# A change to a kernel

A Trainium2 kernel in Tile for eight cores. Each change is traced through the code before it is run; then its result is given, and at the end why.

## The inputs

From the reference program:

~~~python
D_MODEL = 1024
BATCH = 1
SEQ = 512
DEPTH = 1
GRID_W = 64
CTX_LEN = 256
ATTN_HEADS = 8
ATTN_KV_HEADS = 2
ATTN_GROUP = ATTN_HEADS // ATTN_KV_HEADS
ATTN_HEAD_DIM = 64
WINDOW = 128
ATTN_BLOCK = 128
ROPE_BASE = 10000.0
DN_HEADS = 4
DN_HEAD_DIM = 128
DN_CONV = 5
DN_CHUNK = 64
ATTN_Q_W = ATTN_HEADS * ATTN_HEAD_DIM
ATTN_KV_W = ATTN_KV_HEADS * ATTN_HEAD_DIM
DN_W = DN_HEADS * DN_HEAD_DIM
MIX_W = ATTN_Q_W + DN_W
D_IN = ATTN_Q_W + 2 * ATTN_KV_W + 4 * DN_W + 4 * DN_HEADS
IN_SPLITS = (ATTN_Q_W, ATTN_Q_W + ATTN_KV_W, ATTN_Q_W + 2 * ATTN_KV_W,
             ATTN_Q_W + 2 * ATTN_KV_W + 3 * DN_W, ATTN_Q_W + 2 * ATTN_KV_W + 4 * DN_W)
PEER_HEADS = 8
PEER_N_KEYS = 128
PEER_EXPERTS = PEER_N_KEYS ** 2
PEER_KEY_HALF = 128
PEER_TOPK = 16
PEER_BLOCK = 128
DEEPNORM_ALPHA = (2 * DEPTH) ** 0.25
DEEPNORM_BETA = (8 * DEPTH) ** -0.25
LN_EPS = 1e-6
NEG_INF = -1e30
kernel_name = "hybrid_swa_gdn_peer_dit_layer"
_drawn_inputs = setup_float32
def setup_float32(seed: int = 0) -> dict:
    key = jax.random.key(0)
    ks = jax.random.split(key, 22)
    d = D_MODEL
    def nrm(k, shape, s):
        return jax.random.normal(k, shape, jnp.float32) * s
    dt = jnp.exp(jax.random.uniform(ks[9], (DEPTH, 2, DN_HEADS), jnp.float32,
                                    minval=math.log(1e-3), maxval=math.log(1e-1)))
    return {
        "x": nrm(ks[0], (BATCH, SEQ, d), 1.0),
        "c": nrm(ks[1], (BATCH, d), 1.0),
        "ctx": nrm(ks[2], (BATCH, CTX_LEN, d), 1.0),
        "c_ctx": nrm(ks[3], (d,), 1.0),
        "w_ada": nrm(ks[4], (DEPTH, d, 6 * d), d ** -0.5),
        "b_ada": nrm(ks[5], (DEPTH, 6 * d), 0.02),
        "w_in": nrm(ks[6], (DEPTH, d, D_IN), d ** -0.5),
        "conv_w": nrm(ks[7], (DEPTH, DN_CONV, 3 * DN_W), DN_CONV ** -0.5),
        "a_log": jnp.log(jax.random.uniform(ks[8], (DEPTH, 2, DN_HEADS), jnp.float32,
                                            minval=1.0, maxval=16.0)),
        "dt_bias": dt + jnp.log(-jnp.expm1(-dt)),
        "sink": nrm(ks[10], (DEPTH, ATTN_HEADS), 0.5),
        "dn_norm_w": 1.0 + nrm(ks[11], (DEPTH, DN_HEAD_DIM), 0.02),
        "w_out": nrm(ks[12], (DEPTH, MIX_W, d), MIX_W ** -0.5 * DEEPNORM_BETA),
        "ln1_g": 1.0 + nrm(ks[13], (DEPTH, d), 0.02),
        "ln1_b": nrm(ks[14], (DEPTH, d), 0.02),
        "peer_wq": nrm(ks[15], (DEPTH, d, PEER_HEADS * 2 * PEER_KEY_HALF), d ** -0.5),
        "peer_sub_keys": nrm(ks[16], (DEPTH, 2, PEER_N_KEYS, PEER_KEY_HALF), PEER_KEY_HALF ** -0.5),
        "peer_u": nrm(ks[17], (DEPTH, PEER_EXPERTS, d), d ** -0.5),
        "peer_v": nrm(ks[18], (DEPTH, PEER_EXPERTS, d), DEEPNORM_BETA),
        "ln2_g": 1.0 + nrm(ks[19], (DEPTH, d), 0.02),
        "ln2_b": nrm(ks[20], (DEPTH, d), 0.02),
    }
def setup_float32(seed=0):
    import zlib
    import numpy as np
    out = dict(_drawn_inputs(seed))
    spreads = {}
    factors = {'sink': 8.0, 'dn_norm_w': 4.209, 'ln2_g': 2.84, 'ln2_b': 2.949}
    for name, (base, spread) in spreads.items():
        noise = np.random.default_rng([zlib.crc32(name.encode()), seed]).standard_normal(out[name].shape)
        drawn = base * np.exp(spread * noise) if base else spread * noise
        out[name] = jnp.asarray(drawn.astype(out[name].dtype))
    for name, factor in factors.items():
        out[name] = (out[name] * factor).astype(out[name].dtype)
    return out
def setup_inputs():
    return {k: jnp.asarray(v).astype(jnp.bfloat16) for k, v in setup_float32(0).items()}
~~~

## The kernel

This version passes the check below. Parts that the changes do not touch are left out, as marked.

~~~python
import numpy as np
import concourse.bass as bass
from concourse import mybir
ACT = mybir.ActivationFunctionType
ALU = mybir.AluOpType
AX = mybir.AxisListType
F32 = mybir.dt.float32
BF = mybir.dt.bfloat16
FH = mybir.dt.float16
I32 = mybir.dt.int32
G8 = [list(range(8))]
NU = 0
ALPHA = 2.0 ** 0.25
EPS = 1e-6
NEG = -1e30
CAND = [(0, 1, 16), (1, 1, 8), (2, 1, 5), (3, 1, 4), (4, 1, 3), (5, 3, 2), (8, 8, 1)]
NC_ = sum(n * m for _, n, m in CAND)
def input_shard_spec():
    e8 = ("core_a", "core_b", "hbm")
    return {
        "peer_u": (None, e8, None),
        "peer_v": (None, e8, None),
        "peer_wq": (None, None, e8),
        "sink": (None, e8),
        "a_log": (None, "hbm", ("core_a", "core_b")),
        "dt_bias": (None, "hbm", ("core_a", "core_b")),
    }
def _tables():
# ... lines 29 to 86 left out
    ii[:, :256] = np.tile(np.arange(128), 2)[None]
# ... lines 88 to 90 left out
def kernel(tc, ins, outs):
    import ml_dtypes
    nc = tc.nc
    T = _tables()
    out = outs[0]
    V, S, P, PE, SY = nc.vector, nc.scalar, nc.gpsimd, nc.tensor, nc.sync
# ... lines 97 to 106 left out
    def coll(o, i, stream=None, **kw):
        red = "reduce" in kw
        with tc.collective(replica_groups=G8, shared_outs=[o], shared_ins=[i] if red else [], sems=1, stream=stream) as cc:
            (recv,) = cc.sems
            inc = cc.remote_dma_broadcast_einops(o, i, remote_sem=recv, **kw)
            cc.wait_inc(recv, inc, acquire=[o], acquire_for_writing=[i] if red else [])
    cp = tc.alloc_tile_pool(name="cp", bufs=1)
    fp = tc.alloc_tile_pool(name="fp", bufs=1)
    up = tc.alloc_tile_pool(name="up", bufs=5)
    e1 = tc.alloc_tile_pool(name="e1", bufs=1)
    ps = tc.alloc_tile_pool(name="ps", bufs=4, space=bass.MemoryType.PSUM)
    psu = tc.alloc_tile_pool(name="psu", bufs=1, space=bass.MemoryType.PSUM)
    psa = tc.alloc_tile_pool(name="psa", bufs=1, space=bass.MemoryType.PSUM)
    ps2 = tc.alloc_tile_pool(name="ps2", bufs=1, space=bass.MemoryType.PSUM)
    def bank(shape, dt=F32, name="bk"):
        return ps.tile(shape, dt, tag="bk", name=name)
    def abank(shape, dt=F32):
        return psa.tile(shape, dt, tag="ab", name="ab")
    ubt = psu.tile([128, 1024], BF, name="ub")
    def ubank(shape, dt=F32):
        v = ubt[:]
        if dt != BF:
            v = v.bitcast(dt)
        a, b = shape[1:]
        return v[:, 0:a * b].rearrange("p (a b) -> p a b", b=b)
    S.preload_act_table_set("natural_log_exp_and_others")
    vrows = fp.tile([64, 128], BF, name="vrows")
    crows = fp.tile([16, 128], BF, name="crows")
    SY.dma_start(out=crows[0:8, :], in_=ins["c"][0].rearrange("(a p) -> a p", p=128))
    SY.dma_start(out=crows[8:16, :], in_=ins["c_ctx"][:].rearrange("(a p) -> a p", p=128))
    vid = fp.tile([64, 64], BF, name="vid")
    V.memset(vrows[0:32, :], 0.0)
    SY.dma_start(out=vid[:], in_=dr["vid"][bass.ds(dirv, 1)].rearrange("o a b -> (o a) b"))
    badar = fp.tile([1, 6, 128], BF, name="badar")
    S.dma_start(out=badar[:], in_=ins["b_ada"][:].rearrange("o (g n) -> o g n", g=6)[:, :, bass.ds(pid * 128, 128)])
    wad = e1.tile([128, 2, 8, 128], BF, name="wad")
    wada_v = ins["w_ada"][0].rearrange("(kt p) (g n) -> p g kt n", p=128, g=6)
    def load_wad(g, e):
        e.dma_start(out=wad[:, g], in_=wada_v[:, g, :, bass.ds(pid * 128, 128)])
    pdir = cp.tile([128, 3, 128], FH, name="pdir")
    x_sb = e1.tile([128, 6, 1024], BF, name="x_sb")
    for t in range(2):
        P.dma_start(out=x_sb[:, 4 + t], in_=ins["ctx"][0][bass.ds((t + dirv * (1 - 2 * t)) * 128, 128), :])
# ... lines 150 to 154 left out
    P.dma_start(out=pdir[:], in_=dr["pd"][bass.ds(dirv, 1)].rearrange("o a b c -> (o a) b c"))
    small = cp.tile([128, 3], BF, name="small")
    for s in range(3):
        P.dma_start(out=vrows[49 + s:64:3, :], in_=ins["conv_w"][0][:, bass.ds(head * 128 + 512 * s, 128)])
    P.dma_start(out=small[:, 0:1], in_=ins["a_log"][0].to_broadcast([128, 1]))
    P.dma_start(out=small[:, 1:2], in_=ins["dt_bias"][0].to_broadcast([128, 1]))
    P.dma_start(out=small[:, 2:3], in_=ins["sink"][:].to_broadcast([128, 1]))
    P.dma_start(out=vrows[48:49, :], in_=ins["dn_norm_w"][:])
    mb = cp.tile([128, 6, 128], BF, name="mb")
    SY.dma_start(out=mb[:], in_=dr["mb"][:])
    mh = cp.tile([128, 14, 128], FH, name="mh")
    c32 = cp.tile([128, 5, 128], F32, name="c32")
    w_in = ins["w_in"][0].rearrange("(kt p) n -> p kt n", p=128)
    wg = fp.tile([128, 8, 3, 128], BF, name="wg")
    wt = fp.tile([128, 8, 146], BF, name="wt")
# ... lines 170 to 178 left out
    wA = fp.tile([128, 8, 128], BF, name="wA")
# ... lines 180 to 183 left out
    rope = fp.tile([128, 2, 512], FH, name="rope")
    SY.dma_start(out=rope[:], in_=dr["rope"][bass.ds(dirv, 1)].rearrange("o a b c -> (o a) b c"))
    xown = fp.tile([64, 1024], BF, name="xown")
    SY.dma_start(out=xown[:], in_=ins["x"][0][bass.ds(pid * 64, 64), :])
    wad2p = []
    for g in (2, 4):
        wt_ = up.tile([128, 2, 8, 128], BF, tag="ur", name="wad2")
# ... lines 191 to 193 left out
    w_out = fp.tile([128, 8, 1024], BF, name="w_out")
    SY.dma_start(out=w_out[:], in_=ins["w_out"][0].rearrange("(f p) d -> p f d", p=128))
    wq = fp.tile([128, 8, 256], BF, name="wq")
    SY.dma_start(out=wq[:], in_=ins["peer_wq"][0].rearrange("(kt p) n -> p kt n", p=128))
    keys = fp.tile([128, 2, 128], BF, name="keys")
    SY.dma_start(out=keys[:], in_=ins["peer_sub_keys"][0].rearrange("x k d -> k x d"))
    ii = cp.tile([128, 512], I32, name="ii")
    SY.dma_start(out=ii[:], in_=dr["ii"][:])
    u_raw = []
    def load_u(q, dst):
        SY.dma_start(out=dst, in_=ins["peer_u"][0][q * 256:(q + 1) * 256, :].rearrange("(t p) d -> p t d", p=128))
        u_raw.append(dst)
    for q in range(3):
        load_u(q, up.tile([128, 2, 1024], BF, tag="ur", name="ur")[:])
    idb = mb[:, 0]
    oneb = mb[:, 1]
    idh = mh[:, 0]
    tri, blk, one32, id32 = c32[:, 0], c32[:, 1], c32[:, 2], c32[:, 3]
    cst = cp.tile([128, 4], F32, name="cst")
# ... lines 213 to 218 left out
    cv = fp.tile([128, 16], F32, name="cv")
    V.tensor_copy(out=cv[:], in_=vps0[:])
    sc_e = fp.tile([128, 16], F32, name="sc_e")
# ... lines 222 to 224 left out
    scv = fp.tile([128, 16], FH, name="scv")
    V.tensor_mul(scv[:], sc_e[:], cv[:])
    scv2 = scv[:].rearrange("p (c k) -> p k c", c=2)
    one_r = fp.tile([1, 2], BF, name="one_r")
    V.memset(one_r[:], 1.0)
    def ada(gs, name):
        ap_ = bank([128, 8, 2])
        for n, g in enumerate(gs):
            PE.matmul(ap_[:, n, :], lhsT=badar[:, g, :], rhs=one_r[:], start=True, stop=False)
            for k in range(8):
                PE.matmul(ap_[:, n, :], lhsT=wad[:, g, k, :], rhs=scv2[:, k, :], start=False, stop=(k == 7))
        a = fp.tile([128, len(gs), 2], F32, name="ada" + name)
        V.tensor_copy(out=a[:, 0], in_=ap_[:, 0, :])
        V.tensor_scalar_add(a[:, 1], ap_[:, 1, :], 1.0)
        return a
    a1 = ada([0, 1], "1")
    ag1 = cp.tile([128, 8, 4], F32, name="ag1")
    coll(ag1[:], a1[:].rearrange("p g c -> p (g c)"), repeat="R p f -> S p R f")
    st = fp.tile([128, 6, 2, 6], F32, name="st")
    mv = fp.tile([128, 6, 2], F32, name="mv")
    rs = fp.tile([128, 6], F32, name="rs")
    nmr = fp.tile([128, 2], F32, name="nmr")
    xh = e1.tile([128, 6, 1024], FH, name="xh")
# ... lines 248 to 261 left out
    hT = fp.tile([128, 8, 768], FH, name="hT", tag="hT")
    ptc = ps2.tile([128, 8, 256], FH, tag="lg", name="ptc")
# ... lines 264 to 280 left out
    vec = cp.tile([128, 64], F32, name="vec")
    V.tensor_copy(out=vec[:], in_=vps[:])
    V.tensor_copy(out=wt[:, :, 128:129], in_=wt[:, :, bass.ds(pid // 2 + dirv * 4 + 130, 1)])
    V.tensor_copy(out=wt[:, :, 129:130], in_=wt[:, :, bass.ds(pid // 2 + dirv * 4 + 138, 1)])
    dg = fp.tile([128, 15, 128], BF, name="dg")
    for j in [x * 3 + y for y in (1, 0, 2) for x in range(5)]:
        P.tensor_scalar(dg[:, j, :], idb, vec[:, 49 + j:50 + j], None, op0=ALU.mult)
    cin = fp.tile([128, 3, 776], FH, name="cin", tag="big1")
    for lo, hi in ((0, 2), (514, 518), (774, 776)):
        P.memset(cin[:, :, lo:hi], 0.0)
    tokp = fp.tile([128, 6, 130], F32, name="tokp")
    act3 = fp.tile([128, 3, 768], FH, name="act3")
    def mm8(o, l, r):
        for k in range(8):
            PE.matmul(o, lhsT=l(k), rhs=r(k), start=(k == 0), stop=(k == 7))
# ... lines 296 to 298 left out
        V.tensor_copy(out=tokp[:, t], in_=tp[:])
    ET = mybir.EngineType
    act_order = tc.manual_schedule(engines={ET.Activation})
    act_order.__enter__()
    gt_ = fp.tile([128, 9, 6], F32, name="gt_")
# ... lines 304 to 306 left out
    def softplus(o, x, sgn):
        V.scalar_tensor_tensor(nab, x, -1.0, x, op0=ALU.mult, op1=ALU.min)
        S.activation(nab, nab, ACT.Exp)
        S.activation(nab, nab, ACT.Ln, bias=cst[:, 3:4])
        V.tensor_scalar(o, x, sgn, 0.0, op0=ALU.mult, op1=ALU.max)
        V.tensor_add(o, o, nab)
    softplus(gg, spa, 1.0)
    na = fp.tile([128, 1], F32, name="na")
# ... lines 315 to 317 left out
    S.activation(beta, lnb, ACT.Exp, scale=-1.0)
    fcnt = [0]
    def fbank():
        if fcnt[0] < 4:
            fcnt[0] += 1
            return bank([128, 512])[:]
        fcnt[0] += 1
        return ps3.tile([128, 512], F32, tag="fx", name="fx")[:]
    ps2.release()
    ps3 = tc.alloc_tile_pool(name="ps3", bufs=2, space=bass.MemoryType.PSUM, reuse_waits="tile")
    def proj(s, lo, n, eng):
        pc = fbank()
        mm8(pc[:, 0:n], lambda k: wg[:, k, s, :], lambda k: hT[:, k, lo:lo + n])
        c0 = 518 if lo == 512 else 2
        (eng.copy if eng is S else eng.tensor_copy)(cin[:, s, c0:c0 + n], pc[:, 0:n])
    proj(1, 512, 256, V)
    proj(1, 0, 512, V)
    gm = fp.tile([128, 6, 2], F32, name="gm")
    V.memset(gm[:], 0.0)
    V.tensor_copy(out=gm[0:64, :, 0], in_=gg[0:64])
    V.tensor_copy(out=gm[64:128, :, 1], in_=gg[64:128])
# ... lines 339 to 342 left out
    V.tensor_copy(out=gam, in_=gps[:, 0:6])
    gps2 = fp.tile([128, 12], F32, name="gps2")
    V.tensor_copy(out=gps2[:], in_=gps[:, 12:24])
    gtot = fp.tile([128, 12], F32, name="gtot")
    V.tensor_sub(egl, gps[:, 6:12], gam)
    e1.release()
    e2 = tc.alloc_tile_pool(name="e2", bufs=1, reuse_waits="tile")
# ... lines 350 to 352 left out
    sq = e2.tile([128, 2, 768], BF, name="sq")
    def conv(s, o0, i0, n, tb=lambda x: x):
        pc = fbank()
        for j in range(5):
            PE.matmul(pc[:, 0:n], lhsT=dg[:, j * 3 + s, :], rhs=cin[:, s, i0 + j:i0 + j + n], start=(j == 0), stop=(j == 4))
        tb(S.activation(act3[:, s, o0:o0 + n], pc[:, 0:n], ACT.Silu))
        if s != 2:
            V.tensor_mul(sq[:, s, o0:o0 + n], act3[:, s, o0:o0 + n], act3[:, s, o0:o0 + n])
# ... lines 361 to 364 left out
    def tb(i):
        if last[0] is not None:
            tc.add_manual_dep(i.ins, last[0], mybir.DependencyInfo(mybir.DependencyClass.NoSync, mybir.DependencyReason.DATA), reason="act table order")
        last[0] = i.ins.name
        return i
    az = fp.tile([128, 4, 128], FH, name="az")
# ... lines 371 to 374 left out
    def bc(ap, n):
        return ap.unsqueeze(1).to_broadcast([128, n, 128])
    wqT = fp.tile([128, 2, 1024], BF, name="wqT", tag="big1")
    keyT = fp.tile([128, 2, 128], BF, name="keyT")
    M_ = cp.tile([128, 8, 256], FH, name="M_")
    uT = cp.tile([128, 16, 8, 128], BF, name="uT")
    qkr = e2.tile([128, 768], FH, name="qkr")
    klo = e2.tile([64, 768], FH, name="klo")
    rt = e2.tile([128, 2, 512], FH, name="rt")
    qk0 = e2.tile([128, 512], FH, name="qk0")
    am = fp.tile([128, 4, 6], F32, name="am")
    sk32 = fp.tile([128, 1], F32, name="sk32")
    pex = e2.tile([128, 2, 640], FH, name="pex")
    pT_ = e2.tile([128, 2, 5, 128], FH, name="pT_")
    V.tensor_copy(out=sk32[:], in_=small[:, 2:3])
    ut_ = {}
    def f_keys():
        ut_["p"] = ubank([128, 2, 128], BF)
        for x in range(2):
            PE.transpose(ut_["p"][:, x], keys[:, x], idb)
    def f_keys_e():
        S.copy(keyT[:], ut_["p"])
    def f_wq(x):
        ut_["p"] = ubank([128, 8, 128], BF)
        for k in range(8):
            PE.transpose(ut_["p"][:, k], wq[:, k, x * 128:(x + 1) * 128], idb)
    def f_wq_e(x):
        pw = ut_["p"]
        S.copy(wqT[:, x, 0:512], pw[:, 0:4].rearrange("p a b -> p (a b)"))
        V.tensor_copy(out=wqT[:, x, 512:1024], in_=pw[:, 4:8].rearrange("p a b -> p (a b)"))
    def f_M(d2, u):
        ut_["m", d2] = u.bitcast(F32).rearrange("p (a b) -> p a b", b=128)
        for i in range(2):
            for x in range(2):
                PE.matmul(ut_["m", d2][:, 2 * i + x], lhsT=wqT[:, x, tsl(2 * d2 + i)], rhs=keyT[:, x], start=True, stop=True)
    def f_M_e(d2):
        S.copy(M_[:, 2 * d2:2 * d2 + 2], ut_["m", d2].rearrange("p (i x) k -> p i (x k)", x=2))
    ubs = [ubt[:]]
    def f_u(et):
        ut_[et] = ubs[et % len(ubs)].rearrange("p (a b) -> p a b", b=128)
        for dt in range(8):
            PE.transpose(ut_[et][:, dt], u_raw[et // 2][:, et % 2, tsl(dt)], idb)
    def f_u_e(et, eng=None):
        if eng is None:
            eng = (V, S)[et % 2]
        (S.copy if eng is S else V.tensor_copy)(uT[:, et], ut_[et])
    at_ = {}
    def a_mm(w):
        at_["p"] = abank([128, 512])
        if w == 2:
            mm8(at_["p"][:, 0:256], lambda k: wA[:, k, :], lambda k: hT[:, k, 512:768])
        elif w == 0:
            mm8(at_["p"][:], lambda k: wA[:, k, :], lambda k: hT[:, k, 0:512])
        else:
            PE.matmul(at_["p"][:], lhsT=mh[:, 13], rhs=qk0[:], start=True, stop=True)
    def a_ev(w):
        if w == 2:
            S.copy(qkr[64:128, 512:768], at_["p"][64:128, 0:256])
            kl = ps2.tile([128, 1024], F32, tag="lg", name="lg")
            for lo, hi in ((512, 768), (0, 512)):
                PE.matmul(kl[0:64, lo:hi], lhsT=mh[64:128, 10, 0:64], rhs=qkr[64:128, lo:hi], start=True, stop=True)
            S.copy(klo[:, 512:768], kl[0:64, 512:768])
            S.copy(klo[:, 0:512], kl[0:64, 0:512])
        elif w == 0:
            S.copy(qk0[:], at_["p"][:])
            P.tensor_tensor(rt[:, 0], qk0[:], rope[:, 0], op=ALU.mult)
        else:
            V.tensor_tensor(rt[:, 1], at_["p"][:], rope[:, 1], op=ALU.mult)
            V.tensor_tensor(qkr[:, 0:512], rt[:, 0], rt[:, 1], op=ALU.add)
    def blks(b):
        return [x for x in (b - 1, b, b + 1) if 0 <= x < 4]
    def a_lg(b):
        at_["lg"] = lg = ps2.tile([128, 1024], F32, tag="lg", name="lg")
        off = 512 - 128 * len(blks(b))
        for n, kb in enumerate(blks(b)):
            o0 = off + 128 * n
            PE.matmul(lg[:, o0:o0 + 128], lhsT=qkr[0:64, tsl(b)], rhs=klo[:, tsl(kb)], start=True, stop=(kb == b))
            if kb != b:
                PE.matmul(lg[:, o0:o0 + 128], lhsT=idb, rhs=mb[:, 4 if kb < b else 5], start=False, stop=True)
        PE.matmul(lg[:, 512:768], lhsT=qkr[0:64, tsl(b)], rhs=klo[:, 512:768], start=True, stop=True)
    def a_sm(b):
        off = 512 - 128 * len(blks(b))
        L = at_["lg"][:, off:768]
        V.reduce_max(am[:, b, 0:1], L, axis=AX.X)
        V.tensor_scalar(am[:, b, 1:2], am[:, b, 0:1], 0.125, sk32[:], op0=ALU.mult, op1=ALU.max)
        V.tensor_scalar_mul(am[:, b, 2:3], am[:, b, 1:2], -1.0)
        tb(S.activation(pex[:, b % 2, 0:768 - off], L, ACT.Exp, scale=0.125, bias=am[:, b, 2:3], accum_out=am[:, b, 3:4]))
        tb(S.activation(am[:, b, 4:5], sk32[:], ACT.Exp, bias=am[:, b, 2:3]))
    def a_tr(b):
        at_["pp"] = pp = abank([128, 5, 128], FH)
        nb = len(blks(b)) + 2
        for i in range(nb):
            PE.transpose(pp[:, i], pex[:, b % 2, i * 128:(i + 1) * 128], idh)
    def a_pt(b):
        pp = at_["pp"]
        nb = len(blks(b)) + 2
        V.tensor_add(am[:, b, 5:6], am[:, b, 3:4], am[:, b, 4:5])
        V.reciprocal(am[:, b, 5:6], am[:, b, 5:6])
        V.tensor_copy(out=pT_[:, b % 2, 0:nb], in_=pp[:, 0:nb])
    def a_av(b):
        at_["pav"] = pav = abank([128, 64])
        nb = len(blks(b)) + 2
        for i, kb in enumerate(blks(b) + [4, 5]):
            PE.matmul(pav[:], lhsT=pT_[:, b % 2, i], rhs=vat[:, kb], start=(i == 0), stop=(i == nb - 1))
    def a_az(b):
        V.tensor_scalar(az[:, b, 0:64], at_["pav"][:], am[:, b, 5:6], None, op0=ALU.mult)
    rbs, snds = {}, {}
    def x_flip(g):
        src = (o_, az)[g]
        at_["pf"] = pf = abank([128, 512])
        for b in range(4):
            PE.matmul(pf[:, tsl(b)], lhsT=src[:, b], rhs=pdir[:, 1], start=True, stop=False)
            PE.matmul(pf[:, tsl(b)], lhsT=src[:, 3 - b], rhs=pdir[:, 2], start=False, stop=True)
    def x_send(g):
        pf = at_["pf"]
        snds[g] = e2.tile([128, 8, 64], FH, name="snd%d" % g)
        (S.copy if g else V.tensor_copy)(snds[g][:], pf[:].rearrange("p (s j) -> p s j", s=8))
        rbs[g] = e2.tile([128, 8, 64], FH, name="rb%d" % g)
        coll(rbs[g][:], snds[g][:], stream=None if g else "b", rearrange="R p S f -> S p R f")
    def K1():
        ubk["k"] = pk = abank([128, 6, 128], FH)
        for t in (4, 5, 0, 1, 2, 3):
            PE.transpose(pk[:, t], kn[:, tsl(t)], idh)
    def K3():
        ubk["v"] = pv = ubank([128, 6, 128], FH)
        for t in (4, 5, 0, 1, 2, 3):
            PE.transpose(pv[:, t], act3[:, 2, tsl(t)], idh)
    def K1e():
        for t in (4, 5, 0, 1, 2, 3):
            S.mul(kbg[:, t], ubk["k"][:, t], bexp[:, t:t + 1])
    def K2e():
        for t in (4, 5, 0, 1, 2, 3):
            S.mul(kd[:, t], ubk["k"][:, t], kfac[:, t:t + 1])
    def K3e():
        V.tensor_tensor(vb[:], ubk["v"], beta.unsqueeze(2).to_broadcast([128, 6, 128]), op=ALU.mult)
    ubk = {}
    qA, qU = [], []
    pend = []
    def goT():
        if qU:
            pend.append(qU.pop(0))
            f_u(pend[-1])
    def goE(eng=None):
        if pend:
            f_u_e(pend.pop(0), eng)
    def goU(eng=None):
        goT()
        goE(eng)
    nln = fp.tile([128, 12], F32, name="nln")
    rln = fp.tile([128, 12], F32, name="rln")
    def norm(s, tb=lambda x: x):
        n0, nt = (0, 6) if s == 1 else (6, 4)
        pn = bank([128, 8])
        for t in range(nt):
            PE.matmul(pn[:, t:t + 1], lhsT=sq[:, s, t * 128:(t + 1) * 128], rhs=oneb[:, 0:1], start=True, stop=True)
        tb(S.activation(nln[:, n0:n0 + nt], pn[:, 0:nt], ACT.Ln, bias=cst[:, 0:1]))
        V.tensor_scalar(rln[:, n0:n0 + nt], nln[:, n0:n0 + nt], -0.5, 0.0 if s == 1 else float(np.log(128.0 ** -0.5)), op0=ALU.mult, op1=ALU.add)
# ... lines 532 to 534 left out
    colk = fp.tile([128, 6], F32, name="colk")
    colu = fp.tile([128, 4], F32, name="colu")
    bl = fp.tile([128, 6], F32, name="bl")
    ngam = fp.tile([128, 4], F32, name="ngam")
    V.tensor_sub(colk[:], gam, rk)
    ckh = fp.tile([128, 2, 6], FH, name="ckh")
    cuh = fp.tile([128, 2, 4], FH, name="cuh")
    V.tensor_copy(out=ckh[:, 0], in_=colk[:])
    V.tensor_tensor(ckh[:, 1], colk[:], ckh[:, 0], op=ALU.subtract)
    V.tensor_sub(bl[:], gam, lnb)
    V.tensor_add(bl[:], bl[:], rk)
    V.tensor_add(egl, egl, rk)
    V.tensor_sub(ngam[:], rk[:, 0:4], gam[:, 0:4])
    def qnorm():
        norm(0, tb)
        V.tensor_add(colu[:], gam[:, 0:4], rq)
        V.tensor_copy(out=cuh[:, 0], in_=colu[:])
        V.tensor_tensor(cuh[:, 1], colu[:], cuh[:, 0], op=ALU.subtract)
    decL = e2.tile([128, 6, 128], FH, name="decL")
    decU = e2.tile([128, 4, 128], FH, name="decU")
    egr = e2.tile([128, 512], FH, name="egr")
    Am = e2.tile([128, 6, 128], FH, name="Am")
    U = e2.tile([128, 6, 128], FH, name="U")
    Tm = e2.tile([128, 6, 128], FH, name="Tm")
    Xm = e2.tile([128, 6, 128], FH, name="Xm")
    qkT = e2.tile([128, 4, 128], FH, name="qkT")
    kbg = e2.tile([128, 6, 128], FH, name="kbg")
    kd = e2.tile([128, 6, 128], FH, name="kd")
    vb = e2.tile([128, 6, 128], FH, name="vb")
    pkks = {}
    for n, g in enumerate(prs):
        pl = bank([128, 2, 128])
        for i, t in enumerate(range(g.start, g.stop)):
            for y in range(2):
                PE.matmul(pl[:, i], lhsT=ckh[:, y, t:t + 1].to_broadcast([128, 128]), rhs=idh, start=(y == 0), stop=False)
            PE.matmul(pl[:, i], lhsT=idb, rhs=mb[:, 3], start=False, stop=True)
        for i, t in enumerate(range(g.start, g.stop)):
# ... lines 572 to 580 left out
    for n, g in enumerate(prs):
        pat = bank([128, 2, 128], FH)
        for i, t in enumerate(range(g.start, g.stop)):
            PE.transpose(pat[:, i], Am[:, t], idh)
        V.tensor_tensor(Tm[:, g], Am[:, g], bc(mh[:, 7], 2), op=ALU.mult)
        V.tensor_tensor(U[:, g], pat[:], bc(mh[:, 1], 2), op=ALU.mult)
        V.tensor_tensor(U[:, g], U[:, g], bc(idh, 2), op=ALU.add)
        V.tensor_tensor(Tm[:, g], Tm[:, g], bc(idh, 2), op=ALU.add)
    gtI = e2.tile([128, 12, 128], FH, name="gtI")
    MT = gtI
    P.tensor_tensor(gtI[:], idh.unsqueeze(1).to_broadcast([128, 12, 128]), gtot[:].unsqueeze(2).to_broadcast([128, 12, 128]), op=ALU.mult)
    vat = e2.tile([128, 6, 64], FH, name="vat")
    P.tensor_copy(out=vat[:], in_=tokp[:, :, 0:64])
    def ada_b():
        ap_ = abank([1, 512])
        for n in range(2):
            PE.matmul(ap_[:, n * 256:n * 256 + 256], lhsT=one_r[:, 0:1], rhs=badar[:, 2 + 2 * n:4 + 2 * n, :].rearrange("p a b -> p (a b)"), start=True, stop=False)
            for k in range(8):
                PE.matmul(ap_[:, n * 256:n * 256 + 256], lhsT=scv2[:, k, 0:1], rhs=wad2p[n][:, :, k, :], start=False, stop=(k == 7))
        S.copy(arow[:], ap_[:])
        at_["ada"] = ap_ = abank([128, 8, 2])
        for n in range(4):
            PE.matmul(ap_[:, n, 0:1], lhsT=arow[:, n, :], rhs=one_f[:], start=True, stop=True)
    def ada_e():
        a2c = fp.tile([128, 4], F32, name="a2c")
        V.tensor_copy(out=a2c[:], in_=at_["ada"][:, 0:4, 0])
        V.tensor_scalar_add(a2c[:, 2:3], a2c[:, 2:3], 1.0)
        coll(ag2[:], a2c[:], stream="b", repeat="R p f -> S p R f")
    ag2 = cp.tile([128, 8, 4], F32, name="ag2")
    arow = fp.tile([1, 4, 128], F32, name="arow")
    one_f = fp.tile([1, 1], F32, name="one_f")
    P.memset(one_f[:], 1.0)
    order.__exit__(None, None, None)
    def attn(b):
        a_lg(b)
        a_sm(b)
        a_tr(b)
        a_pt(b)
        a_av(b)
        a_az(b)
    def level(l):
# ... lines 622 to 627 left out
        for n, g in enumerate(prs):
            pU = bank([128, 4, 128])
            pUT.append(pU)
            for i, t in enumerate(range(g.start, g.stop)):
                PE.matmul(pU[:, i], lhsT=idh, rhs=U[:, t], start=True, stop=False)
                PE.matmul(pU[:, i], lhsT=Tm[:, t], rhs=Xm[:, t], start=False, stop=True)
            if l < 4:
                for i, t in enumerate(range(g.start, g.stop)):
                    PE.matmul(pU[:, 2 + i], lhsT=Xm[:, t], rhs=Tm[:, t], start=True, stop=True)
            S.copy(U[:, g], pUT[n][:, 0:2])
            if l < 4:
                V.tensor_tensor(Tm[:, g], Tm[:, g], pUT[n][:, 2:4], op=ALU.add)
# ... lines 640 to 653 left out
    ps2 = tc.alloc_tile_pool(name="ps2b", bufs=1, space=bass.MemoryType.PSUM, reuse_waits="tile")
# ... lines 655 to 662 left out
    xT = e2.tile([128, 8, 64], F32, name="xT")
# ... lines 664 to 667 left out
    ur3 = fp.tile([128, 3, 2, 1024], BF, name="ur3", tag="hT")
# ... lines 669 to 676 left out
    f_keys_e()
    f_wq(0)
    f_wq_e(0)
    u_ = e2.tile([128, 6, 128], FH, name="u_")
    w_ = e2.tile([128, 6, 128], FH, name="w_")
    wT = e2.tile([128, 4, 128], FH, name="wT")
    St = e2.tile([128, 12, 128], FH, name="St")
    order_c = [8, 9, 10, 11] + list(range(8))
    def uw(g):
        pw_ = bank([128, 4, 128])
        for i, t in enumerate(range(g.start, g.stop)):
            PE.matmul(pw_[:, i], lhsT=U[:, t], rhs=kbg[:, t], start=True, stop=True)
            PE.matmul(pw_[:, 2 + i], lhsT=U[:, t], rhs=vb[:, t], start=True, stop=True)
        S.copy(w_[:, g], pw_[:, 0:2])
        V.tensor_copy(out=u_[:, g], in_=pw_[:, 2:4])
    def mt(g):
        t0 = g.start
        for h in range(2):
            pm = bank([128, 2, 128])
            for i in range(2):
                PE.matmul(pm[:, i], lhsT=w_[hs2[h], t0 + i], rhs=kd[hs2[h], t0 + i], start=True, stop=True)
            V.tensor_tensor(MT[:, 2 * t0 + h:2 * t0 + 4:2], gtI[:, 2 * t0 + h:2 * t0 + 4:2], pm[:], op=ALU.subtract)
    def chain(n):
        c = order_c[n]
        t, h = c // 2, c % 2
        pS = ubank([128, 1, 128])[:, 0]
        PE.matmul(pS, lhsT=kd[hs2[h], t], rhs=u_[hs2[h], t], start=True, stop=(n == 0))
        if n > 0:
            PE.matmul(pS, lhsT=MT[:, c], rhs=St[:, c], start=False, stop=True)
        V.tensor_copy(out=St[:, order_c[n + 1]], in_=pS)
    qd = e2.tile([128, 512], FH, name="qd")
    vn = e2.tile([128, 4, 128], FH, name="vn")
    o_ = e2.tile([128, 4, 128], FH, name="o_")
    St2 = St[:].rearrange("p (t h) e -> p t h e", h=2)
    hold = {}
    def o_pre(k):
        if k == 0:
            hold["pwt"] = pwt = bank([128, 4, 128])
            for t in range(4):
                PE.matmul(pwt[:, t], lhsT=kbg[:, t], rhs=U[:, t], start=True, stop=True)
            S.copy(wT[:], pwt[:])
        elif k in (1, 2):
            if k == 1:
                hold["pr"] = bank([128, 4, 128])
            for t in (2 * k - 2, 2 * k - 1):
                for y in range(2):
                    PE.matmul(hold["pr"][:, t], lhsT=cuh[:, y, t:t + 1].to_broadcast([128, 128]), rhs=idh, start=(y == 0), stop=(y == 1))
            if k == 2:
                tb(S.activation(egr[:], hold["pr"][:].rearrange("p a b -> p (a b)"), ACT.Exp))
                P.tensor_tensor(qd[:], qn[:, 0:512], egr[:], op=ALU.mult)
        elif k in (3, 4):
            if k == 3:
                hold["pu"] = bank([128, 4, 128])
            for t in (2 * k - 6, 2 * k - 5):
                for y in range(2):
                    PE.matmul(hold["pu"][:, t], lhsT=cuh[:, y, t:t + 1].to_broadcast([128, 128]), rhs=idh, start=(y == 0), stop=False)
                PE.matmul(hold["pu"][:, t], lhsT=idb, rhs=mb[:, 2], start=False, stop=True)
                tb(S.activation(decU[:, t], hold["pu"][:, t], ACT.Exp, bias=ngam[:, t:t + 1]))
        else:
            pq = bank([128, 4, 128])
            for t in range(4):
                PE.matmul(pq[:, t], lhsT=kn[:, tsl(t)], rhs=qn[:, tsl(t)], start=True, stop=True)
            V.tensor_tensor(qkT[:], pq[:], decU[:], op=ALU.mult)
    def o_part(t0):
        pws = bank([128, 2, 2, 128])
        for i in range(2):
            PE.matmul(pws[:, i], lhsT=wT[:, t0 + i], rhs=St2[:, t0 + i], start=True, stop=True)
        V.tensor_tensor(vn[0:64, t0:t0 + 2], u_[0:64, t0:t0 + 2], pws[0:64, :, 0], op=ALU.subtract)
        V.tensor_tensor(vn[64:128, t0:t0 + 2], u_[64:128, t0:t0 + 2], pws[64:128, :, 1], op=ALU.subtract)
        po = bank([128, 2, 2, 128])
        for i in range(2):
            t = t0 + i
            PE.matmul(po[:, i], lhsT=qd[:, tsl(t)], rhs=St2[:, t], start=True, stop=False)
            PE.matmul(po[:, i], lhsT=qkT[:, t], rhs=vn[:, t].unsqueeze(1).to_broadcast([128, 2, 128]), start=False, stop=True)
        S.copy(o_[0:64, t0:t0 + 2], po[0:64, :, 0])
        S.copy(o_[64:128, t0:t0 + 2], po[64:128, :, 1])
    uw(prs[0])
    mt(prs[0])
# ... lines 755 to 762 left out
    mt(prs[2])
    for n in range(6, 11):
        chain(n)
    attn(3)
    x_flip(1)
    x_send(1)
    for k in range(6):
        o_pre(k)
    o_part(0)
    o_part(2)
    for q in range(6, 8):
        load_u(q, up.tile([128, 2, 1024], BF, tag="ur", name="ur")[:])
# ... lines 775 to 779 left out
    ps2.release()
    ps2 = tc.alloc_tile_pool(name="ps2c", bufs=1, space=bass.MemoryType.PSUM, reuse_waits="tile")
    ubs.extend([ps2.tile([128, 1024], BF, name="ubt%d" % i)[:] for i in range(2)])
    f_wq(1)
    f_wq_e(1)
    for i in range(3):
        f_M(i, ubs[(i + 1) % 3])
    for i in range(4):
        f_M_e(i)
        if i == 0:
            f_M(3, ubs[1])
    B8 = [128, 8, 64]
    def dvec(ap):
        return ap.unsqueeze(2).to_broadcast(B8)
    def tvec(ap):
        return ap.unsqueeze(1).to_broadcast(B8)
    ex4 = e2.tile([128, 4, 8, 64], FH, name="ex4")
    for i, src in enumerate((vec[:, 16:24], vec[:, 24:32], ag2[:, :, 2], ag2[:, :, 1])):
        P.tensor_copy(out=ex4[:, i], in_=dvec(src))
# ... lines 799 to 803 left out
    PE.matmul(pat_[:, 1], lhsT=mh[:, 11], rhs=od, start=False, stop=True)
    cat = e2.tile([128, 8, 64], FH, name="cat", tag="vb")
    S.copy(cat[:, 0:4], pat_[:, 0])
    zw = e2.tile([128, 4, 64], F32, name="zw", tag="Am")
    V.tensor_scalar(zw[:], pat_[:, 1], vec[:, 48:49], None, op0=ALU.mult)
    r1a = e2.tile(B8, FH, name="r1a")
    py0 = abank([128, 8, 64])
    for dt in range(8):
        for f in range(4):
            PE.matmul(py0[:, dt], lhsT=w_out[:, f, tsl(dt)], rhs=cat[:, f], start=(f == 0), stop=(f == 3))
    for _ in range(2):
        goT()
    goE(S)
    goE(S)
    t32 = e2.tile(B8, F32, name="t32", tag="gtI")
    V.tensor_tensor(t32[:], py0[:], dvec(ag2[:, :, 0]), op=ALU.mult)
    V.tensor_tensor(r1a[:], t32[:], xT[:], op=ALU.add)
    osum = e2.tile([128, 4, 64], F32, name="osum", tag="kbg")
    V.tensor_tensor(osum[:], rbs[0][:, 0::2], rbs[0][:, 1::2], op=ALU.add)
    osq = e2.tile([128, 4, 64], BF, name="osq", tag="w_")
    S.activation(osq[:], osum[:], ACT.Square)
# ... lines 825 to 827 left out
    rms = e2.tile([128, 4, 64], F32, name="rms", tag="Tm")
    S.activation(rms[:], pms[:], ACT.Ln, bias=cst[:, 0:1], scale=1.0 / 128)
    S.activation(rms[:], rms[:], ACT.Exp, scale=-0.5)
    goT()
    goT()
    V.tensor_tensor(cat[:, 4:8], osum[:], rms[:], op=ALU.mult)
    py = bank([128, 8, 64])
    for dt in range(8):
        for f in range(4, 8):
            PE.matmul(py[:, dt], lhsT=w_out[:, f, tsl(dt)], rhs=cat[:, f], start=(f == 4), stop=(f == 7))
    goE(S)
    goE(S)
    r1h = e2.tile(B8, FH, name="r1h")
    r1 = e2.tile(B8, FH, name="r1")
    V.tensor_tensor(r1h[:], py[:], dvec(ag2[:, :, 0]), op=ALU.mult)
    V.tensor_tensor(r1[:], r1h[:], r1a[:], op=ALU.add)
    def lnT(src, out_ap, i, sub=None):
        xq = e2.tile(B8, BF, name="lxq", tag="decL")
        goT()
        S.activation(xq[:], src, ACT.Square)
        goE(S)
        ps0 = bank([128, 64])
        ps1 = bank([128, 64])
        for dt in range(8):
            PE.matmul(ps0[:], lhsT=oneb, rhs=src[:, dt], start=(dt == 0), stop=(dt == 7))
        for dt in range(8):
            PE.matmul(ps1[:], lhsT=oneb, rhs=xq[:, dt], start=(dt == 0), stop=(dt == 7))
        goT()
        m = e2.tile([128, 4, 64], F32, name="lm", tag="Xm")
        m16 = e2.tile([128, 2, 64], FH, name="lm16", tag="decU")
        d = e2.tile(B8, FH, name="ld", tag="sq")
        V.tensor_scalar_mul(m16[:, 0], ps0[:], 1.0 / 1024)
        V.tensor_scalar_mul(m[:, 0], ps0[:], 1.0 / 1024)
        V.tensor_tensor(d[:], src, tvec(m16[:, 0]), op=ALU.subtract)
        V.tensor_mul(m[:, 1], m[:, 0], m[:, 0])
        V.scalar_tensor_tensor(m[:, 2], ps1[:], 1.0 / 1024, m[:, 1], op0=ALU.mult, op1=ALU.subtract)
        V.tensor_scalar_max(m[:, 2], m[:, 2], 0.0)
        V.tensor_tensor(d[:], d[:], ex4[:, i], op=ALU.mult)
        S.activation(m[:, 3], m[:, 2], ACT.Ln, bias=cst[:, 0:1])
        S.activation(m16[:, 1], m[:, 3], ACT.Exp, scale=-0.5)
        goE(S)
        V.tensor_tensor(d[:], d[:], tvec(m16[:, 1]), op=ALU.mult)
        return d
    x1 = cp.tile(B8, FH, name="x1")
    d1 = lnT(r1[:], None, 0)
    V.tensor_tensor(x1[:], d1[:], ex4[:, 1], op=ALU.add)
    h2 = cp.tile([128, 4, 8, 16], FH, name="h2")
    d2 = lnT(x1[:], None, 2)
    q4 = lambda ap: ap.rearrange("p d (q l) -> p d q l", q=4)
    V.tensor_tensor(h2[:].rearrange("p q d l -> p d q l"), q4(d2[:]), q4(ex4[:, 3]), op=ALU.add)
    h2g = cp.tile([128, 8, 512], FH, name="h2g")
    coll(h2g[:], h2[:].rearrange("p q d l -> p (q d l)"), stream="c", repeat="R p f -> S p R f")
    x1r = cp.tile([128, 2, 256], F32, name="x1r")
    gt2r = cp.tile([128, 256], F32, name="gt2r")
    g2h = cp.tile([128, 8], FH, name="g2h")
    P.tensor_copy(out=g2h[:], in_=ag2[:, :, 3])
    while qU:
        goU()
    S.preload_act_table_set("gelu_and_others")
    order.__exit__(None, None, None)
    if _dbg is not None:
        for n, t in (("hT", hT), ("Am", Am), ("U", U), ("St", St[:, 0:8]), ("o_", o_), ("az", az), ("x1", x1), ("M_", M_)):
            _dbg(n, t if isinstance(t, bass.AP) else t[:])
    ps2.release()
    psa.release()
# ... lines 893 to 899 left out
def peer(tc, nc, cp, out, L):
    V, S, P, PE, SY = nc.vector, nc.scalar, nc.gpsimd, nc.tensor, nc.sync
    coll, h2g, M_, uT, ii, mh, cst, ins, gt2r, x1r, c32, dr, g2h, x1 = (L[k] for k in ("coll", "h2g", "M_", "uT", "ii", "mh", "cst", "ins", "gt2r", "x1r", "c32", "dr", "g2h", "x1"))
    pid = L["pid"]
    pp = tc.alloc_tile_pool(name="pp", bufs=1, reuse_waits="tile")
    wp = tc.alloc_tile_pool(name="wp", bufs=2, reuse_waits="tile")
    v_sb = pp.tile([128, 16, 1024], BF, name="v_sb")
    for q in range(4):
        P.tensor_copy(out=v_sb[:, q * 4, 0:1], in_=h2g[:, 0, 0:1])
        SY.dma_start(out=v_sb[:, q * 4:q * 4 + 4], in_=ins["peer_v"][0][q * 512:(q + 1) * 512, :].rearrange("(t p) d -> p t d", p=128))
    ln2r = pp.tile([128, 2, 256], BF, name="ln2r")
# ... lines 911 to 913 left out
    ps = tc.alloc_tile_pool(name="psb", bufs=6, space=bass.MemoryType.PSUM)
    pso = tc.alloc_tile_pool(name="pso", bufs=2, space=bass.MemoryType.PSUM)
    def bank(shape, dt=F32):
        return ps.tile(shape, dt, tag="bk", name="bk")
    tsl = lambda t: slice(t * 128, (t + 1) * 128)
    idh = mh[:, 0]
    cm = pp.tile([128, 2], I32, name="cm")
    V.memset(cm[:, 0:1], -128)
    V.memset(cm[:, 1:2], 127)
    cb = pp.tile([128, NC_], F32, name="cb")
    V.tensor_copy(out=cb[:], in_=ii[:, 256:256 + NC_])
    io = pp.tile([128, 128, 16], FH, name="io")
    P.tensor_copy(out=io[:], in_=mh[:, 12].unsqueeze(2).to_broadcast([128, 128, 16]))
    h2v = h2g[:].rearrange("p r (q d l) -> p q d r l", q=4, d=8)
    h2q = pp.tile([128, 4, 8, 8, 16], FH, name="h2q")
    act = pp.tile([128, 16, 512], FH, name="act")
    sE = pp.tile([128, 4, 256], F32, name="sE")
    st_ = {}
    r3p = [pp.tile([128, 3, 128], FH, name="r3p%d" % i) for i in range(2)]
    for i in range(2):
        P.memset(r3p[i][:], 0.0)
    def scores(q):
        V.tensor_copy(out=h2q[:, q], in_=h2v[:, q])
        sp = bank([128, 256])
        for dt in range(8):
            PE.matmul(sp[:], lhsT=h2q[:, q, dt].rearrange("p r l -> p (r l)"), rhs=M_[:, dt, :], start=(dt == 0), stop=(dt == 7))
        st_["sp", q] = sp
    def rows():
        pg = bank([128, 256])
        for dt in range(8):
            PE.matmul(pg[dt // 2 * 32:dt // 2 * 32 + 32, dt % 2 * 128:dt % 2 * 128 + 128], lhsT=g2h[:, dt:dt + 1].to_broadcast([128, 32]), rhs=idh,
                      start=True, stop=True, tile_position=(0, dt // 2 * 32))
        S.copy(gt2r[:], pg[:])
        px1 = bank([128, 2, 256])
        for dt in range(8):
            for h in range(2):
                PE.matmul(px1[dt // 2 * 32:dt // 2 * 32 + 32, h, dt % 2 * 128:dt % 2 * 128 + 128], lhsT=x1[:, dt, h * 32:h * 32 + 32], rhs=idh,
                          start=True, stop=True, tile_position=(0, dt // 2 * 32))
        S.mul(x1r[:], px1[:], ALPHA)
    def topk(q):
        V.scalar_tensor_tensor(sE[:, q].bitcast(I32), st_["sp", q][:].bitcast(I32), cm[:, 0:1], ii[:, 0:256], op0=ALU.bitwise_and, op1=ALU.bitwise_or)
        VX = wp.tile([128, 2, 2, 16], F32, name="VX")
        tm = wp.tile([128, 2, 128], F32, name="tm")
# ... lines 957 to 963 left out
        ix = wp.tile([128, 2, 16], I32, name="ix")
        V.tensor_scalar(ix[:], VX[:, :, 0, :].bitcast(I32), cm[:, 1:2], None, op0=ALU.bitwise_and)
        V.tensor_scalar(VX[:, 0, 1, :], ix[:, 0], 128.0, None, op0=ALU.mult)
        V.tensor_copy(out=VX[:, 1, 1, :], in_=ix[:, 1])
        C = wp.tile([128, 2, NC_], F32, name="C")
# ... lines 969 to 977 left out
        m16 = wp.tile([128, 16], F32, name="m16")
        tm2 = wp.tile([128, NC_], F32, name="tm2")
        V.max(m16[:, 0:8], C[:, 0])
        ex = wp.tile([128, NC_], F32, name="ex")
        V.tensor_scalar(ex[:], C[:, 0], m16[:, 0:1], None, op0=ALU.subtract)
        th = wp.tile([128, NC_], F32, name="th")
        st_["tk", q] = C, VX, m16, tm2, ex, th
    def topk_b(q):
# ... lines 986 to 989 left out
        sl_ = wp.tile([128, NC_], F32, name="sl_")
        V.tensor_scalar(sl_[:], C[:, 0], m16[:, 15:16], None, op0=ALU.is_ge)
        K = wp.tile([128, 2, NC_], F32, name="K")
        V.scalar_tensor_tensor(K[:, 0], cb[:], 16384.0, C[:, 1], op0=ALU.mult, op1=ALU.add)
        V.tensor_tensor(K[:, 0], K[:, 0], sl_[:], op=ALU.mult)
        kk = wp.tile([128, 2, 16], F32, name="kk")
        tm3 = wp.tile([128, 2, NC_], F32, name="tm3")
# ... lines 997 to 1002 left out
        ki = wp.tile([128, 3, 16], I32, name="ki")
        V.tensor_copy(out=ki[:, 0], in_=kk[:, 0, :])
        z = wp.tile([128, 1], F32, name="z")
# ... lines 1006 to 1013 left out
        V.tensor_copy(out=r3[:, 0:2, :], in_=ki[:, 1:3])
        V.tensor_tensor(K[:, 1], ex[:], cb[:], op=ALU.add)
        V.tensor_tensor(K[:, 1], K[:, 1], sl_[:], op=ALU.mult)
        cf = wp.tile([128, 16], F32, name="cf")
        V.tensor_copy(out=cf[:], in_=ki[:, 0])
# ... lines 1019 to 1023 left out
    def lists(q):
        prt = bank([128, 3, 128], FH)
        for kd in range(3):
            PE.transpose(prt[:, kd], r3p[q % 2][:, kd], idh)
        rS = wp.tile([128, 8, 3, 16], FH, name="rS")
        S.copy(rS[:], prt[:].rearrange("p d (s l) -> p s d l", s=8))
        li = wp.tile([128, 3, 16], FH, name="li")
        coll(li[:].rearrange("p d l -> p (d l)"), rS[:].rearrange("p s d l -> p s (d l)"), reduce="R p S f -> S p f", op=ALU.add)
        st_["li", q] = li
    def onehot(q):
        li = st_["li", q]
        Ba = wp.tile([128, 128, 16], FH, name="Ba")
        Aa = wp.tile([128, 128, 16], FH, name="Aa")
        bc = lambda x: x.unsqueeze(1).to_broadcast([128, 128, 16])
        V.tensor_tensor(Aa[:], io[:], bc(li[:, 0]), op=ALU.is_equal)
        V.tensor_tensor(Aa[:], Aa[:], bc(li[:, 2]), op=ALU.mult)
        V.tensor_tensor(Ba[:], io[:], bc(li[:, 1]), op=ALU.is_equal)
        st_["AB", q] = Aa, Ba
    def wmm(q):
        Aa, Ba = st_["AB", q]
        ws = wp.tile([128, 8, 16, 16], FH, name="ws")
        for c in range(4):
            pw = bank([128, 4, 128])
            for i in range(4):
                PE.matmul(pw[:, i], lhsT=Ba[:, :, c * 4 + i], rhs=Aa[:, :, c * 4 + i], start=True, stop=True)
            S.copy(ws[:, :, :, c * 4:c * 4 + 4].rearrange("p s l j -> p j s l"), pw[:].rearrange("p j (s l) -> p j s l", s=8))
        wr = pp.tile([128, 8, 16, 16], FH, name="wr%d" % q)
        coll(wr[:].rearrange("p r l j -> p r (l j)"), ws[:].rearrange("p s l j -> p s (l j)"), stream="b", rearrange="R p S f -> S p R f")
        st_["wr", q] = wr
    def actmm(e):
        pa = bank([128, 4, 128])
        for dt in range(8):
            PE.matmul(pa[:], lhsT=uT[:, e, dt, :], rhs=h2q[:, :, dt].rearrange("p q r l -> p q (r l)"), start=(dt == 0), stop=(dt == 7))
        st_["pa", e] = pa
    def gelu(e):
        S.activation(act[:, e], st_["pa", e][:].rearrange("p a b -> p (a b)"), ACT.Gelu)
    def gmul(q, h):
        if h == 0:
            st_["Gt", q] = wp.tile([128, 16, 8, 16], FH, name="Gt")
        e = slice(h * 8, h * 8 + 8)
        V.tensor_tensor(st_["Gt", q][:, e], st_["wr", q][:, :, e].rearrange("p r l j -> p l r j"), act[:, e, tsl(q)].rearrange("p e (r j) -> p e r j", r=8), op=ALU.mult)
    rs_sb = [pp.tile([128, 256], BF, name="rs_sb%d" % h) for h in range(2)]
    def vmm(q, part):
        hh = part // 2
        if part % 2 == 0:
            st_["po", q, hh] = pso.tile([128, 512], F32, tag="po", name="po")
        po = st_["po", q, hh]
        for e in range(part % 2 * 8, part % 2 * 8 + 8):
            PE.matmul(po[:], lhsT=st_["Gt", q][:, e].rearrange("p r j -> p (r j)"), rhs=v_sb[:, e, hh * 512:(hh + 1) * 512], start=(e == 0), stop=(e == 15))
    def vout(q, hh):
        ob = wp.tile([128, 2, 256], BF, name="ob")
        for i in range(2):
            S.copy(ob[:, i], st_["po", q, hh][:, i * 256:(i + 1) * 256])
            r0 = (hh * 2 + i) * 32 + (q % 2) * 16
            coll(rs_sb[q // 2][r0:r0 + 16, :], ob[:, i], stream="b" if i else None, reduce="R (S h) n -> S h n", op=ALU.add)
    def final_a(h):
        y = pp.tile([128, 256], F32, name="y%d" % h)
        V.tensor_tensor(y[:], rs_sb[h][:], gt2r[:], op=ALU.mult)
        V.tensor_tensor(y[:], y[:], x1r[:, h], op=ALU.add)
        st = pp.tile([128, 6], F32, name="st%d" % h)
        V.bn_stats(st[:], y[:])
        mv = pp.tile([128, 8], F32, name="mv%d" % h)
        V.bn_aggr(mv[:, 0:2], st[:])
        V.scalar_tensor_tensor(mv[:, 1:2], mv[:, 0:1], mv[:, 0:1], mv[:, 1:2], op0=ALU.mult, op1=ALU.add)
        st_["fin", h] = y, mv
    def final_b(h):
# ... lines 1090 to 1092 left out
        V.tensor_copy(out=mv[:, 2:4], in_=pmv[:])
# ... lines 1094 to 1098 left out
        yo = pp.tile([128, 256], BF, name="yo%d" % h)
        V.scalar_tensor_tensor(yo[:], y[:], mv[:, 6:7], ln2r[:, 1], op0=ALU.mult, op1=ALU.add)
        st_["yo", h] = yo
    def send(h):
        yo = st_["yo", h]
        yg = pp.tile([128, 8, 256], BF, name="yg%d" % h)
        coll(yg[:], yo[:], stream="c", repeat="R p f -> S p R f")
        ov = out[0].rearrange("(r h t) (q f) -> h q t r f", h=2, t=32, q=4)
        for qd in range(4):
            (S if h and qd % 2 else SY).dma_start(out=ov[h, qd], in_=yg[qd * 32:qd * 32 + 32])
    ev = []
    def at(t, f, *a):
        ev.append((t, len(ev), f, a))
    D, W = 8.3, 3.55
# ... lines 1113 to 1150 left out
    def gm(q, h, t):
        nonlocal dclk
        t = max(t, wrt[q])
        at(t, gmul, q, h)
        dclk = max(dclk, t) + 0.6
        gdone.append((q, h))
        return t + 0.7
# ... lines 1158 to 1194 left out
    ET = mybir.EngineType
    with tc.manual_schedule(engines={ET.PE, ET.Activation, ET.DVE, ET.Pool}):
        for _, _, f, a in ev:
# ... lines 1198 to 1205 left out
~~~

## The check

Each version is built for the chip and then run in the instruction-level simulator with its race detector on. The run must end, and the outputs must be finite and agree with the reference within bounds. A version can fail by a data race, a semaphore race, a deadlock, NaN or inf, wrong values, a read of memory that it has not written, or a refusal by the build. The simulator fills memory that was never written with NaN and refuses most reads of bytes that still belong to an earlier tile. Tile gives a tile its slot at its first write; tiles of one tag take their slots in the order in which the code first writes them, while other ready work may be reordered; a deadlock over slots is found when the kernel is built.

## Change 1, to the kernel above

~~~diff
--- before.py
+++ after.py
@@ -408,7 +408,7 @@
             for x in range(2):
                 PE.matmul(ut_["m", d2][:, 2 * i + x], lhsT=wqT[:, x, tsl(2 * d2 + i)], rhs=keyT[:, x], start=True, stop=True)
     def f_M_e(d2):
-        S.copy(M_[:, 2 * d2:2 * d2 + 2], ut_["m", d2].rearrange("p (i x) k -> p i (x k)", x=2))
+        (S.copy, V.tensor_copy)[d2 % 2](out=M_[:, 2 * d2:2 * d2 + 2], in_=ut_["m", d2].rearrange("p (i x) k -> p i (x k)", x=2))
     ubs = [ubt[:]]
     def f_u(et):
         ut_[et] = ubs[et % len(ubs)].rearrange("p (a b) -> p a b", b=128)
@@ -586,9 +586,7 @@
         V.tensor_tensor(U[:, g], pat[:], bc(mh[:, 1], 2), op=ALU.mult)
         V.tensor_tensor(U[:, g], U[:, g], bc(idh, 2), op=ALU.add)
         V.tensor_tensor(Tm[:, g], Tm[:, g], bc(idh, 2), op=ALU.add)
-    gtI = e2.tile([128, 12, 128], FH, name="gtI")
-    MT = gtI
-    P.tensor_tensor(gtI[:], idh.unsqueeze(1).to_broadcast([128, 12, 128]), gtot[:].unsqueeze(2).to_broadcast([128, 12, 128]), op=ALU.mult)
+    MT = e2.tile([128, 12, 128], FH, name="MT", tag="gtI")
     vat = e2.tile([128, 6, 64], FH, name="vat")
     P.tensor_copy(out=vat[:], in_=tokp[:, :, 0:64])
     def ada_b():
@@ -687,15 +685,15 @@
         for i, t in enumerate(range(g.start, g.stop)):
             PE.matmul(pw_[:, i], lhsT=U[:, t], rhs=kbg[:, t], start=True, stop=True)
             PE.matmul(pw_[:, 2 + i], lhsT=U[:, t], rhs=vb[:, t], start=True, stop=True)
-        S.copy(w_[:, g], pw_[:, 0:2])
-        V.tensor_copy(out=u_[:, g], in_=pw_[:, 2:4])
+        S.mul(w_[:, g], pw_[:, 0:2], -1.0)
+        S.copy(u_[:, g], pw_[:, 2:4])
     def mt(g):
         t0 = g.start
         for h in range(2):
             pm = bank([128, 2, 128])
             for i in range(2):
                 PE.matmul(pm[:, i], lhsT=w_[hs2[h], t0 + i], rhs=kd[hs2[h], t0 + i], start=True, stop=True)
-            V.tensor_tensor(MT[:, 2 * t0 + h:2 * t0 + 4:2], gtI[:, 2 * t0 + h:2 * t0 + 4:2], pm[:], op=ALU.subtract)
+            (S.copy if h else V.tensor_copy)(out=MT[:, 2 * t0 + h:2 * t0 + 4:2], in_=pm[:])
     def chain(n):
         c = order_c[n]
         t, h = c // 2, c % 2
@@ -703,7 +701,10 @@
         PE.matmul(pS, lhsT=kd[hs2[h], t], rhs=u_[hs2[h], t], start=True, stop=(n == 0))
         if n > 0:
             PE.matmul(pS, lhsT=MT[:, c], rhs=St[:, c], start=False, stop=True)
-        V.tensor_copy(out=St[:, order_c[n + 1]], in_=pS)
+        if n == 0:
+            V.tensor_copy(out=St[:, order_c[1]], in_=pS)
+        else:
+            V.scalar_tensor_tensor(St[:, order_c[n + 1]], St[:, c], gtot[:, c:c + 1], pS, op0=ALU.mult, op1=ALU.add)
     qd = e2.tile([128, 512], FH, name="qd")
     vn = e2.tile([128, 4, 128], FH, name="vn")
     o_ = e2.tile([128, 4, 128], FH, name="o_")
@@ -763,11 +764,12 @@
     mt(prs[2])
     for n in range(6, 11):
         chain(n)
+    for k in range(5):
+        o_pre(k)
     attn(3)
+    o_pre(5)
     x_flip(1)
     x_send(1)
-    for k in range(6):
-        o_pre(k)
     o_part(0)
     o_part(2)
     for q in range(6, 8):
@@ -780,14 +782,6 @@
     ps2.release()
     ps2 = tc.alloc_tile_pool(name="ps2c", bufs=1, space=bass.MemoryType.PSUM, reuse_waits="tile")
     ubs.extend([ps2.tile([128, 1024], BF, name="ubt%d" % i)[:] for i in range(2)])
-    f_wq(1)
-    f_wq_e(1)
-    for i in range(3):
-        f_M(i, ubs[(i + 1) % 3])
-    for i in range(4):
-        f_M_e(i)
-        if i == 0:
-            f_M(3, ubs[1])
     B8 = [128, 8, 64]
     def dvec(ap):
         return ap.unsqueeze(2).to_broadcast(B8)
@@ -804,6 +798,10 @@
     PE.matmul(pat_[:, 1], lhsT=mh[:, 11], rhs=od, start=False, stop=True)
     cat = e2.tile([128, 8, 64], FH, name="cat", tag="vb")
     S.copy(cat[:, 0:4], pat_[:, 0])
+    f_wq(1)
+    f_wq_e(1)
+    for i in range(3):
+        f_M(i, ubs[(i + 1) % 3])
     zw = e2.tile([128, 4, 64], F32, name="zw", tag="Am")
     V.tensor_scalar(zw[:], pat_[:, 1], vec[:, 48:49], None, op0=ALU.mult)
     r1a = e2.tile(B8, FH, name="r1a")
@@ -811,10 +809,11 @@
     for dt in range(8):
         for f in range(4):
             PE.matmul(py0[:, dt], lhsT=w_out[:, f, tsl(dt)], rhs=cat[:, f], start=(f == 0), stop=(f == 3))
-    for _ in range(2):
-        goT()
-    goE(S)
-    goE(S)
+    for i in range(4):
+        f_M_e(i)
+        if i == 0:
+            f_M(3, ubs[1])
+    goT()
     t32 = e2.tile(B8, F32, name="t32", tag="gtI")
     V.tensor_tensor(t32[:], py0[:], dvec(ag2[:, :, 0]), op=ALU.mult)
     V.tensor_tensor(r1a[:], t32[:], xT[:], op=ALU.add)
@@ -883,6 +882,8 @@
     P.tensor_copy(out=g2h[:], in_=ag2[:, :, 3])
     while qU:
         goU()
+    while pend:
+        goE()
     S.preload_act_table_set("gelu_and_others")
     order.__exit__(None, None, None)
     if _dbg is not None:
~~~

### Trace

1. The diff, hunk by hunk.
 - `f_M_e`: odd `d2` moves from ACT to DVE, by keyword call; PSUM `ut_["m", d2]` into `M_`.
 - `gtI` and its Pool multiply go; `MT` becomes an e2 tile, tag "gtI".
 - `uw`: `w_` is negated by `S.mul`; `u_` moves to ACT.
 - `mt`: a plain copy of `pm` into `MT`, DVE for h=0, ACT for h=1.
 - `chain`: for n>0, `scalar_tensor_tensor` with `St[:, c]`, `gtot[:, c:c + 1]` and `pS`.
 - `o_pre(0..4)` go ahead of `attn(3)`, and `o_pre(5)` directly behind it.
 - `f_wq(1)`, its evacuation and `f_M(0..2)` move behind the `cat` copy.
 - `f_M_e(0..3)` and `f_M(3)` move behind the `py0` matmuls. There, two `goT` and two `goE` become one `goT`.
 - `while pend: goE()` is added at the end.

2. Recurrence algebra. The old line wrote MT[c] = I*gtot[:, c] - pm, with pm = w^T kd. The matmul `lhsT=MT[:, c], rhs=St[:, c]` gives MT^T St, so the diagonal contributes gtot[i, c]*St[i, c, :], one factor per output partition. The new code stores -w, hence MT = -pm, and the vector instruction adds `St[:, c]` times the per-partition scalar `gtot[:, c:c + 1]`. The sum is the same, and the decay no longer rounds through an FH diagonal.

3. The loop by hand, order_c = [8, 9, 10, 11, 0, ..., 7].
 - n=0: c=8, t=4, h=0; one matmul with start and stop; copy to `St[:, 9]`. St[8] is not read.
 - n=1: c=9; reads MT[9] and St[9]; writes St[10].
 - n=4: c=0, next 1.
 - n=10: c=6, next 7, the last.
 Each n>0 reads the slice that the previous trip wrote. `o_part` reads t=0..3, so c=0..7; c=0 is written at n=3. Every slice has its writer.

4. Could another reader of `w_` meet the flipped sign? In the printed lines only `mt` reads it. `o_part` uses `wT`, which `o_pre(0)` forms from `kbg` and `U` with the positive sign, then subtracts. `osq` reuses only the tag. The sign stays consistent.

5. Operand legality. The vector instruction has St (SBUF, FH), a [128,1] F32 pointer scalar and pS in PSUM. The Trainium skill's PSUM page says a VectorE instruction may take at most one tensor input from PSUM; there is one. Its other tensor input and the scalar both start at partition 0, so no two SBUF tensor inputs start in different quadrants. All outputs of the new copies are in SBUF, so the 4-byte PSUM write rule is not touched. The copies take `out=`/`in_=`, the argument names the language gives for ScalarE's copy.

6. Slot of tag "gtI". MT takes 12*128*2 = 3072 bytes, as gtI did; `t32` takes 8*64*4 = 2048. First writes come in code order: MT in `mt(prs[0])`, then `t32`. MT's last reader is chain(10), before `t32` in the code, and does not wait on `t32`. Was `gtot` written before chain? Its fill falls in left-out lines, but the old Pool instruction read all 12 columns far earlier under the same name. The fp tag "gtot" has no later printed claimant, so the bytes are live.

7. MT's writers now sit on two engines. For t0=0, h=0 writes c=0,2 and h=1 writes c=1,3: disjoint, and chain's matmul reads after them in program order, so Tile orders both. Each `pm` is its own "bk" bank, so the ACT and DVE reads do not meet in one bank.

8. `o_pre` earlier. It reads `cuh`, `qn`, `kn`, `U`, `kbg`, `ngam` and the constants `idh`, `idb` and `mb`. Between the old and new places stand only `attn(3)`, `x_flip(1)` and `x_send(1)`, which write lg, pex, am, pp, pT_, pav, az, pf, snd1 and rb1. None is an input. Can held banks starve? `pwt` ends at the copy to wT, `pr` at the egr activation, `pu` at the fourth decU activation; all come before `attn(3)`, which uses psa and ps2. At k=3 at most `pu` is held open across calls, one of four slots. `o_pre(5)` reads decU after all four writes. The `tb` chain follows code order, so its edges point forward.

9. The moved M block. `f_wq(1)` writes ubt after chain's last pS read in program order; ubs[0] is ubt.
 - f_M(0) goes to ubs[1], f_M(1) to ubs[2], and f_M(2) to ubs[0] once `f_wq_e(1)` has read it.
 - f_M_e(0) on ACT frees ubs[1], then f_M(3) refills it; f_M_e(1) on DVE, (2) on ACT, (3) on DVE.
 Is there a cycle under manual order? PE runs f_wq(1), f_M(0..2), py0, f_M(3). DVE runs the wqT half, zw, f_M_e(1), f_M_e(3). ACT runs cat, the other wqT half, f_M_e(0), f_M_e(2). If py0 needs `pat_`'s slot it waits on zw, which waits only on work earlier in the code. Every wait points backward in the code. The allocation of `pat_` is left out; its second half is read by zw after f_wq(1) and f_M(0..2), so it would matter only if it lay in one of the ubs tiles.

10. Transpose queue depth, with qU full. The single goT leaves [a]. The next pair gives [a, b, c], and two goE leave [c]. In `lnT`: [c, d], then [d], [d, e], [e]. The second leaves [g]; each goU adds one and removes one. Without `while pend`, the last uT tile would never be written; the new loop evacuates it before ps2 is released. Three pending entries need three different et%3; `len(ubs)` is 3, so consecutive values fit. The filling of qU is left out. The single goT comes after f_M_e(3) in the code, so its target is read out first.

11. M_ columns 2*d2 and 2*d2+1 for d2=0..3 are all still written before `peer` reads them. No collective is reordered against another by the printed moves.

12. Weighing. No printed line yields a fault. The riskiest access is the three-deep rotation over ubs, closed by `ubs[et % len(ubs)]` with three tiles and by `while pend: goE()`; next is the split of the decay out of MT, closed by `St[:, c], gtot[:, c:c + 1]`. Left-out lines on `pat_` and qU leave a small doubt. The forecast is a pass.

Verdict before the run: it passes the check (chance of passing: 88 in 100).

### Result

The version passed the check.

## Why change 1 passed

A near version read memory that it had not written, or went out of bounds:

~~~text
concourse.bass_interp.WorkerFailure: Worker process crashed during simulation: 1 (exit code 1), 2 (exit code 1), 3 (exit code 1), 4 (exit code 1), 5 (exit code 1), 6 (exit code 1), 7 (exit code 1), 8 (exit code 1)
Worker 1 raised RuntimeError: Attempt to read data for sbuf tensor uT_573 (id: 59) accessed memory that's uninitialized
(The other workers' errors are in this exception's `raised`, and on stderr.)
~~~

From that version to this one:

~~~diff
--- before.py
+++ after.py
@@ -883,4 +883,6 @@
     while qU:
         goU()
+    while pend:
+        goE()
     S.preload_act_table_set("gelu_and_others")
     order.__exit__(None, None, None)
~~~

The place most easily broken is the drain of the `uT` transposes. The change replaces two `goT()` and two `goE(S)` after the `py0` matmuls with a single `goT()`, so one transposed tile more than before waits in `pend` from there on. Each `lnT` call adds two tiles and evacuates two, and `goU` in `while qU:` appends one and pops the oldest, so the surplus never shrinks. When `qU` is empty, one entry is still in `pend`: transposed into PSUM, not yet copied to `uT[:, et]`.

`while pend:` with `goE()` copies it out before `ps2.release()`. The near version differs only in lacking these two lines. All eight workers crash, and the one error printed, worker 1's, is a read of `uT_573` that is "uninitialized"; the likely reader is `lhsT=uT[:, e, dt, :]` in `actmm`, which reads one tile of `uT` per call. The deciding rule comes from the code and the message: every entry put in `pend` needs its own `goE`, or a slice of `uT` is read unwritten.

The other large edit also holds: with `w_` negated, `MT` is minus the product, and `St[:, c], gtot[:, c:c + 1]` restores the decay term.

The trace in hindsight. The forecast was right. Step 10 decided it: it counted the surplus entry and said that without `while pend` the last `uT` tile would stay unwritten, which the near version's run shows. The orders that step 9 lists, and its "Every wait points backward in the code", match the printed lines, and it says itself that the allocation of `pat_` is left out. Step 10 took a full `qU` and step 9 the bank of `pat_` on left-out lines, and step 6 the filling of `gtot`; the pass settles these for the simulator, not for a chip.

To carry over. When a change removes one evacuation from a software pipeline that is drained by a loop over its input queue, count what is still pending when that queue runs empty, and find the line that drains it before the consumer reads.
